# Opening of the even-layer input projection: first weight slab loaded in k-slices, with a k-outer matmul loop over four PSUM banks

A Trainium2 kernel in raw Bass, reviewed for correctness before it was run.

## The reference

~~~python
import jax, jax.numpy as jnp
from jax import lax
import numpy as np
D_MODEL = 1024
BATCH = 1
SEQ = 256
DEPTH = 2
DEC_BATCH = 8
DEC_SEQ = 1
PAST_LEN = 1024
PAGE_SIZE = 128
N_EVEN = (DEPTH + 1) // 2
N_ODD = DEPTH // 2
MIX_WIDTH = D_MODEL
CONV_CH = MIX_WIDTH // 2
CONV_GROUPS = 8
CONV_W = 3
SGU_CH = MIX_WIDTH // 2
SGU_GROUPS = 4
SGU_GROUP_CH = SGU_CH // SGU_GROUPS
CHUNK = 128
N_HEADS = 16
HEAD_DIM = MIX_WIDTH // N_HEADS
N_KV_HEADS = 4
GROUP = N_HEADS // N_KV_HEADS
ROPE_DIM = HEAD_DIM // 4
ROPE_THETA = 500000.0
IDX_HEADS = 8
IDX_DIM = 64
IDX_ROPE_DIM = IDX_DIM // 4
TOPK_MAX = 256
Q_BLOCK = 64
D_FF = 256 * ((8 * D_MODEL // 3 + 255) // 256)
N_EXPERTS = 8
TOP_K = 2
D_EXPERT = D_MODEL
ALPHA = (2 * DEPTH) ** 0.25
BETA = (8 * DEPTH) ** -0.25
LN_EPS = 1e-5
EVEN_IN = 3 * CONV_CH + 2 * SGU_CH
EVEN_SPLITS = [CONV_CH, 2 * CONV_CH, 3 * CONV_CH, 3 * CONV_CH + SGU_CH]
Q_END = N_HEADS * HEAD_DIM
K_END = Q_END + N_KV_HEADS * HEAD_DIM
V_END = K_END + N_KV_HEADS * HEAD_DIM
QI_END = V_END + IDX_HEADS * IDX_DIM
KI_END = QI_END + IDX_DIM
ODD_IN = KI_END + IDX_HEADS
ODD_SPLITS = [Q_END, K_END, V_END, QI_END, KI_END]
kernel_name = 'hybrid_conv_sgu_dsa_moe_decoder_step'
def layer_norm(x, g, b):
    xf = x.astype(jnp.float32)
    mu = jnp.mean(xf, axis=-1, keepdims=True)
    var = jnp.mean(jnp.square(xf - mu), axis=-1, keepdims=True)
    return ((xf - mu) * lax.rsqrt(var + LN_EPS) * g.astype(jnp.float32) + b.astype(jnp.float32)).astype(x.dtype)
def deepnorm(x, f, g, b):
    return layer_norm(ALPHA * x + f, g, b)
def rope_partial(x, pos, rot_dim):
    half = rot_dim // 2
    inv = ROPE_THETA ** (-jnp.arange(half, dtype=jnp.float32) / half)
    ang = pos.astype(jnp.float32)[:, None] * inv[None, :]
    cos = jnp.cos(ang)[:, None, :]
    sin = jnp.sin(ang)[:, None, :]
    xf = x.astype(jnp.float32)
    x1, x2, rest = xf[..., :half], xf[..., half:rot_dim], xf[..., rot_dim:]
    out = jnp.concatenate([x1 * cos - x2 * sin, x1 * sin + x2 * cos, rest], axis=-1)
    return out.astype(x.dtype)
def short_conv(z, prev, w):
    t = z.shape[1]
    ext = jnp.concatenate([prev.astype(z.dtype), z], axis=1)
    y = sum(w[j] * ext[:, j:j + t] for j in range(CONV_W))
    return y, ext[:, -(CONV_W - 1):]
def chunk_mix(v, w_s, b_s):
    bsz, t = v.shape[:2]
    pad = (-t) % CHUNK
    vp = jnp.pad(v, ((0, 0), (0, pad), (0, 0), (0, 0)))
    n = (t + pad) // CHUNK
    vc = vp.reshape(bsz, n, CHUNK, SGU_GROUPS, SGU_GROUP_CH)
    causal = jnp.tril(jnp.ones((CHUNK, CHUNK), dtype=bool))
    wm = jnp.where(causal[None], w_s, 0.0).astype(v.dtype)
    s = jnp.einsum('gij,bnjgc->bnigc', wm, vc) + b_s.T[None, None, :, :, None].astype(v.dtype)
    return s.reshape(bsz, n * CHUNK, SGU_GROUPS, SGU_GROUP_CH)[:, :t]
def even_mixer(x, conv_prev, w_in, conv_w, sgu_g, sgu_bn, sgu_w, sgu_b, w_out):
    bsz, t, _ = x.shape
    h = x @ w_in
    gate_b, gate_c, h_in, u, v = jnp.split(h, EVEN_SPLITS, axis=-1)
    conv_out, conv_state = short_conv(gate_c * h_in, conv_prev, conv_w)
    y_a = gate_b * conv_out
    v_n = layer_norm(v, sgu_g, sgu_bn)
    s = chunk_mix(v_n.reshape(bsz, t, SGU_GROUPS, SGU_GROUP_CH), sgu_w, sgu_b).reshape(bsz, t, SGU_CH)
    y_b = u * s
    return jnp.concatenate([y_a, y_b], axis=-1) @ w_out, conv_state, v_n
def odd_project(x, w_in, pos):
    bsz, t, _ = x.shape
    h = x @ w_in
    q, k, v, qi, ki, wi = jnp.split(h, ODD_SPLITS, axis=-1)
    q = rope_partial(q.reshape(bsz, t, N_HEADS, HEAD_DIM), pos, ROPE_DIM)
    k = rope_partial(k.reshape(bsz, t, N_KV_HEADS, HEAD_DIM), pos, ROPE_DIM)
    v = v.reshape(bsz, t, N_KV_HEADS, HEAD_DIM)
    qi = rope_partial(qi.reshape(bsz, t, IDX_HEADS, IDX_DIM), pos, IDX_ROPE_DIM)
    ki = rope_partial(ki.reshape(bsz, t, 1, IDX_DIM), pos, IDX_ROPE_DIM)[:, :, 0]
    wi = wi.astype(jnp.float32) * (IDX_HEADS ** -0.5)
    return q, k, v, qi, ki, wi
def dsa_attend(q, qi, wi, qpos, kidx, gather_kv, topk):
    bsz, tq = q.shape[:2]
    n_keys = kidx.shape[1]
    dots = jnp.einsum('bthd,bsd->bths', qi.astype(jnp.float32), kidx.astype(jnp.float32)) * (IDX_DIM ** -0.5)
    score = jnp.einsum('bth,bths->bts', wi, jax.nn.relu(dots))
    admissible = jnp.arange(n_keys)[None, None, :] <= qpos[None, :, None]
    score = jnp.where(admissible, score, -jnp.inf)
    top_val, sel = lax.top_k(score, topk)
    valid = jnp.isfinite(top_val)
    k_sel, v_sel = gather_kv(sel)
    qg = q.reshape(bsz, tq, N_KV_HEADS, GROUP, HEAD_DIM).astype(jnp.float32)
    logits = jnp.einsum('btkgd,btskd->btkgs', qg, k_sel.astype(jnp.float32)) * (HEAD_DIM ** -0.5)
    logits = jnp.where(valid[:, :, None, None, :], logits, -jnp.inf)
    p = jax.nn.softmax(logits, axis=-1)
    out = jnp.einsum('btkgs,btskd->btkgd', p, v_sel.astype(jnp.float32))
    return out.reshape(bsz, tq, N_HEADS * HEAD_DIM).astype(q.dtype)
def dsa_prompt(q, k, v, qi, ki, wi):
    bsz, t = q.shape[:2]
    topk = min(TOPK_MAX, t // 4)
    bidx = jnp.arange(bsz)[:, None, None]
    def gather(sel):
        return k[bidx, sel], v[bidx, sel]
    def block(start):
        sl = lambda a: lax.dynamic_slice_in_dim(a, start, Q_BLOCK, axis=1)
        qpos = start + jnp.arange(Q_BLOCK)
        return dsa_attend(sl(q), sl(qi), sl(wi), qpos, ki, gather, topk)
    outs = lax.map(block, jnp.arange(0, t, Q_BLOCK))
    return jnp.moveaxis(outs, 0, 1).reshape(bsz, t, N_HEADS * HEAD_DIM)
def dsa_sample(q, k, v, qi, ki, wi, ck, cv, cki, page_table):
    bsz, t = q.shape[:2]
    past = page_table.shape[1] * PAGE_SIZE
    topk = min(TOPK_MAX, (past + t) // 4)
    ki_past = cki[page_table].reshape(bsz, past, IDX_DIM)
    ki_all = jnp.concatenate([ki_past.astype(ki.dtype), ki], axis=1)
    bidx = jnp.arange(bsz)[:, None, None]
    def gather(sel):
        in_past = (sel < past)[..., None, None]
        sp = jnp.minimum(sel, past - 1)
        phys = page_table[bidx, sp // PAGE_SIZE]
        slot = sp % PAGE_SIZE
        sn = jnp.clip(sel - past, 0, t - 1)
        k_g = jnp.where(in_past, ck[phys, slot].astype(k.dtype), k[bidx, sn])
        v_g = jnp.where(in_past, cv[phys, slot].astype(v.dtype), v[bidx, sn])
        return k_g, v_g
    qpos = past + jnp.arange(t)
    return dsa_attend(q, qi, wi, qpos, ki_all, gather, topk)
def swiglu(x, w1, w3, w2):
    return (jax.nn.silu(x @ w1) * (x @ w3)) @ w2
def moe_swiglu(x, wr, br, w1, w3, w2):
    logits = (x @ wr).astype(jnp.float32) + br.astype(jnp.float32)
    top_val, top_idx = lax.top_k(logits, TOP_K)
    gates = jax.nn.softmax(top_val, axis=-1)
    combine = jnp.einsum('btk,btke->bte', gates, jax.nn.one_hot(top_idx, N_EXPERTS, dtype=jnp.float32))
    y = jnp.zeros_like(x)
    for e in range(N_EXPERTS):
        h = jax.nn.silu(x @ w1[e]) * (x @ w3[e])
        y = y + (combine[..., e:e + 1].astype(x.dtype) * h) @ w2[e]
    return y
def setup_inputs(seed: int = 0) -> dict:
    key = jax.random.key(seed)
    ks = jax.random.split(key, 32)
    nrm = lambda k, shape, s: jax.random.normal(k, shape, jnp.float32) * s
    n_pages = PAST_LEN // PAGE_SIZE
    used = DEC_BATCH * n_pages
    n_pool = used + max(1, used // 4)
    page_table = jax.random.permutation(ks[6], n_pool)[:used].reshape(DEC_BATCH, n_pages).astype(jnp.int32)
    return {
        'x_prompt': nrm(ks[0], (BATCH, SEQ, D_MODEL), 1.0),
        'x_sample': nrm(ks[1], (DEC_BATCH, DEC_SEQ, D_MODEL), 1.0),
        'cache_k': nrm(ks[2], (N_ODD, n_pool, PAGE_SIZE, N_KV_HEADS, HEAD_DIM), 1.0),
        'cache_v': nrm(ks[3], (N_ODD, n_pool, PAGE_SIZE, N_KV_HEADS, HEAD_DIM), 1.0),
        'cache_kidx': nrm(ks[4], (N_ODD, n_pool, PAGE_SIZE, IDX_DIM), 1.0),
        'state_conv': nrm(ks[5], (N_EVEN, DEC_BATCH, CONV_W - 1, CONV_CH), 1.0),
        'page_table': page_table,
        'ln1_g': 1.0 + nrm(ks[7], (DEPTH, D_MODEL), 0.05),
        'ln1_b': nrm(ks[8], (DEPTH, D_MODEL), 0.02),
        'ln2_g': 1.0 + nrm(ks[9], (DEPTH, D_MODEL), 0.05),
        'ln2_b': nrm(ks[10], (DEPTH, D_MODEL), 0.02),
        'w_in_even': nrm(ks[11], (N_EVEN, D_MODEL, EVEN_IN), D_MODEL ** -0.5),
        'conv_w': nrm(ks[12], (N_EVEN, CONV_W, CONV_CH), CONV_W ** -0.5),
        'sgu_ln_g': 1.0 + nrm(ks[13], (N_EVEN, SGU_CH), 0.05),
        'sgu_ln_b': nrm(ks[14], (N_EVEN, SGU_CH), 0.02),
        'sgu_w': nrm(ks[15], (N_EVEN, SGU_GROUPS, CHUNK, CHUNK), CHUNK ** -0.5),
        'sgu_b': 1.0 + nrm(ks[16], (N_EVEN, SGU_GROUPS, CHUNK), 0.1),
        'w_out_even': nrm(ks[17], (N_EVEN, MIX_WIDTH, D_MODEL), BETA * MIX_WIDTH ** -0.5),
        'ffn_w1': nrm(ks[18], (N_EVEN, D_MODEL, D_FF), D_MODEL ** -0.5),
        'ffn_w3': nrm(ks[19], (N_EVEN, D_MODEL, D_FF), D_MODEL ** -0.5),
        'ffn_w2': nrm(ks[20], (N_EVEN, D_FF, D_MODEL), BETA * D_FF ** -0.5),
        'w_in_odd': nrm(ks[21], (N_ODD, D_MODEL, ODD_IN), D_MODEL ** -0.5),
        'w_out_odd': nrm(ks[22], (N_ODD, N_HEADS * HEAD_DIM, D_MODEL), BETA * (N_HEADS * HEAD_DIM) ** -0.5),
        'router_w': nrm(ks[23], (N_ODD, D_MODEL, N_EXPERTS), D_MODEL ** -0.5),
        'router_b': nrm(ks[24], (N_ODD, N_EXPERTS), 0.01),
        'moe_w1': nrm(ks[25], (N_ODD, N_EXPERTS, D_MODEL, D_EXPERT), D_MODEL ** -0.5),
        'moe_w3': nrm(ks[26], (N_ODD, N_EXPERTS, D_MODEL, D_EXPERT), D_MODEL ** -0.5),
        'moe_w2': nrm(ks[27], (N_ODD, N_EXPERTS, D_EXPERT, D_MODEL), BETA * D_EXPERT ** -0.5),
    }
def reference(x_prompt, x_sample, cache_k, cache_v, cache_kidx, state_conv, page_table,
              ln1_g, ln1_b, ln2_g, ln2_b, w_in_even, conv_w, sgu_ln_g, sgu_ln_b, sgu_w, sgu_b,
              w_out_even, ffn_w1, ffn_w3, ffn_w2, w_in_odd, w_out_odd, router_w, router_b,
              moe_w1, moe_w3, moe_w2):
    bp, tp, _ = x_prompt.shape
    past = page_table.shape[1] * PAGE_SIZE
    pos_p = jnp.arange(tp)
    pos_s = past + jnp.arange(x_sample.shape[1])
    xp, xs = x_prompt, x_sample
    k_p, v_p, ki_p, conv_p = [], [], [], []
    k_s, v_s, ki_s, conv_s, chunk_s = [], [], [], [], []
    for layer in range(DEPTH):
        i = layer // 2
        if layer % 2 == 0:
            ew = (w_in_even[i], conv_w[i], sgu_ln_g[i], sgu_ln_b[i], sgu_w[i], sgu_b[i], w_out_even[i])
            zero_prev = jnp.zeros((bp, CONV_W - 1, CONV_CH), xp.dtype)
            mp, cp, _ = even_mixer(xp, zero_prev, *ew)
            ms, cs, vs = even_mixer(xs, state_conv[i], *ew)
            conv_p.append(cp)
            conv_s.append(cs)
            chunk_s.append(vs)
            xp = deepnorm(xp, mp, ln1_g[layer], ln1_b[layer])
            xs = deepnorm(xs, ms, ln1_g[layer], ln1_b[layer])
            xp = deepnorm(xp, swiglu(xp, ffn_w1[i], ffn_w3[i], ffn_w2[i]), ln2_g[layer], ln2_b[layer])
            xs = deepnorm(xs, swiglu(xs, ffn_w1[i], ffn_w3[i], ffn_w2[i]), ln2_g[layer], ln2_b[layer])
        else:
            qp, kp, vp, qip, kip, wip = odd_project(xp, w_in_odd[i], pos_p)
            ap = dsa_prompt(qp, kp, vp, qip, kip, wip) @ w_out_odd[i]
            qs, kn, vn, qis, kis, wis = odd_project(xs, w_in_odd[i], pos_s)
            a_s = dsa_sample(qs, kn, vn, qis, kis, wis, cache_k[i], cache_v[i], cache_kidx[i], page_table) @ w_out_odd[i]
            k_p.append(kp)
            v_p.append(vp)
            ki_p.append(kip)
            k_s.append(kn)
            v_s.append(vn)
            ki_s.append(kis)
            xp = deepnorm(xp, ap, ln1_g[layer], ln1_b[layer])
            xs = deepnorm(xs, a_s, ln1_g[layer], ln1_b[layer])
            mw = (router_w[i], router_b[i], moe_w1[i], moe_w3[i], moe_w2[i])
            xp = deepnorm(xp, moe_swiglu(xp, *mw), ln2_g[layer], ln2_b[layer])
            xs = deepnorm(xs, moe_swiglu(xs, *mw), ln2_g[layer], ln2_b[layer])
    y_prompt, y_sample = xp, xs
    k_prompt, v_prompt, kidx_prompt = jnp.stack(k_p), jnp.stack(v_p), jnp.stack(ki_p)
    conv_prompt = jnp.stack(conv_p)
    k_sample, v_sample, kidx_sample = jnp.stack(k_s), jnp.stack(v_s), jnp.stack(ki_s)
    conv_sample = jnp.stack(conv_s)
    chunk_v_sample = jnp.stack(chunk_s)
    return (y_prompt, y_sample, k_prompt, v_prompt, kidx_prompt, conv_prompt,
            k_sample, v_sample, kidx_sample, conv_sample, chunk_v_sample)
_drawn_inputs = setup_inputs
def setup_inputs(seed=0):
    import zlib
    import numpy as np
    out = dict(_drawn_inputs(seed))
    spreads = {}
    factors = {'sgu_ln_b': 3.013, 'router_b': 5.914}
    for name, (base, spread) in spreads.items():
        noise = np.random.default_rng([zlib.crc32(name.encode()), seed]).standard_normal(out[name].shape)
        drawn = base * np.exp(spread * noise) if base else spread * noise
        out[name] = __import__('jax').numpy.asarray(drawn.astype(out[name].dtype))
    for name, factor in factors.items():
        out[name] = (out[name] * factor).astype(out[name].dtype)
    return out
~~~

## The kernel before

This version passed the check below.

Parts that the change does not touch are left out, as marked.

~~~python
from contextlib import ExitStack
import numpy as np
import concourse.bass as bass
from concourse import mybir
F32 = mybir.dt.float32
I32 = mybir.dt.int32
U32 = mybir.dt.uint32
ALU = mybir.AluOpType
ACT = mybir.ActivationFunctionType
AX = mybir.AxisListType.X
P = 128
D = 1024
KD = D // P
TP, TS = 256, 8
T = TP + TS
CH = 512
FF = 2816
KF = FF // P
NE = 8
CAP = 96
WIDE = 128
ROUNDS = -(-(TP + TS) // CAP)
MAXP = NE + 6
PAST, PAGE = 1024, 128
NPOOL = 80
NPG = PAST // PAGE
RUN = 8
TOPK_P, TOPK_S = 64, 256
ALPHA = 4.0 ** 0.25
EPS = 1e-5
NEG = -1e30
TAKEN = -3e38
NSLOT = 6
NB = 4
V_LN1G, V_LN1B, V_LN2G, V_LN2B, V_SG, V_SB, V_CW, NVEC = 0, 16, 32, 48, 64, 68, 72, 84
QI, KI, KK, VV, QQ = 0, 4, 5, 7, 9
ROPED = [QI, QI + 1, QI + 2, QI + 3, KI, KK, KK + 1] + [QQ + c for c in range(KD)]
class Count:
    def __init__(self, sem):
        self.sem, self.base, self.k, self.phase = sem, 0, 0, 0
    def inc(self, ins, by=1):
        ins.then_inc(self.sem, by)
        self.k += by
# ... lines 44 to 51 left out
def build(nc, x_cols, cache_k, cache_v, cache_kidx, state_conv, state_cols, vec_cols, page_table,
# ... lines 53 to 57 left out
    with ctx:
        ctx.enter_context(nc.allow_non_contiguous_dma(reason="small tables and packed vectors"))
        def sb(name, shape, dt=F32):
            return ctx.enter_context(nc.sbuf_tensor(name, shape, dt))
        def sem(name):
            return ctx.enter_context(nc.semaphore(name))
# ... lines 64 to 129 left out
        ps = [ctx.enter_context(nc.psum_tensor(f"ps{i}", [P, 512], F32)) for i in range(8)]
# ... lines 131 to 143 left out
        S = [a.rearrange("p (u h s) -> p u h s", u=2, h=2)
             for a in (scr[:, 2048:3072], scr[:, 3072:4096], hT[:, 0:4, :].rearrange("p c t -> p (c t)")[:, 0:1024])]
        PT = [scr[:, a:a + 1024] for a in (4096, 5120, 0)]
# ... lines 147 to 149 left out
        X = cache[:, 0:1032]
# ... lines 151 to 154 left out
        SS = slot[1][:, 0:1032]
# ... lines 156 to 168 left out
        KT = [a.rearrange("p (g j x) -> p g j x", g=NPG, j=2) for a in places]
# ... lines 170 to 212 left out
        HT = T // 2
# ... lines 214 to 218 left out
        KH = KF // 2
# ... lines 220 to 223 left out
        down_b = [flat(yT)[:, (7 * a + 5) * HT:(7 * a + 7) * HT].rearrange("p (b t) -> p b t", b=2) for a in range(2)]
        def slab(s, k, n):
            return slot[s][:, 0:k * n].rearrange("p (k n) -> p k n", k=k)
        consts_in, even_in, idx_in = sem("consts_in"), sem("even_in"), sem("idx_in")
        x_in = [sem(f"x_in{i}") for i in range(4)]
        first_in = sem("first_in")
        slab_in = [sem(f"slab_in{s}") for s in range(NSLOT + 1)]
        pool_consts, causal_w = sem("pool_consts"), sem("causal_w")
# ... lines 232 to 261 left out
        spt_done, spt_copied, sv_done, om_done = sem("spt_done"), sem("spt_copied"), sem("sv_done"), sem("om_done")
        so_t, so_done = sem("so_t"), sem("so_done")
        route_in, route_done, gate_e = sem("route_in"), sem("route_done"), sem("gate_e")
        xt_t, xt_copied, rows_stored = sem("xt_t"), sem("xt_copied"), sem("rows_stored")
        passes_stored = sem("passes_stored")
        wr_ready, wr_t, wr_copied = sem("wr_ready"), sem("wr_t"), sem("wr_copied")
        part_read, tvar_done, tstd_done, tscale_done = sem("part_read"), sem("tvar_done"), sem("tstd_done"), sem("tscale_done")
        l_done, l_copied, xhat_done = sem("l_done"), sem("l_copied"), sem("xhat_done")
        chosen, counted, passes_ready = sem("chosen"), sem("counted"), sem("passes_ready")
        sel_ready, sel_done, sel_copied = sem("sel_ready"), sem("sel_done"), sem("sel_copied")
        xg_in, rowk_ready, gb_in = sem("xg_in"), sem("rowk_ready"), sem("gb_in")
        list_ready, xq_t, xq_copied = sem("list_ready"), sem("xq_t"), sem("xq_copied")
        k_used, m_used, w13_done, w2_done = sem("k_used"), sem("m_used"), sem("w13_done"), sem("w2_done")
        gated, h_done, h_t, h_copied, o_free = sem("gated"), sem("h_done"), sem("h_t"), sem("h_copied"), sem("o_free")
        res_in = [sem(f"res_in{t}") for t in range(3)]
        zeros_ready, rows_cleared = sem("zeros_ready"), sem("rows_cleared")
        own_ready, sum_done, lpart, lfold = sem("own_ready"), sem("sum_done"), sem("lpart"), sem("lfold")
        fvar, fstd, final_ready = sem("fvar"), sem("fstd"), sem("final_ready")
        even_stored, state_stored, kv_stored, y_stored = (
            sem("even_stored"), sem("state_stored"), sem("kv_stored"), sem("y_stored"))
        dchain, tchain = sem("dchain"), sem("tchain")
        wsum_done, tsum_done, p1_copied = sem("wsum_done"), sem("tsum_done"), sem("p1_copied")
        dsum_done, hsum_done, d1_copied, down_ready = sem("dsum_done"), sem("hsum_done"), sem("d1_copied"), sem("down_ready")
        block = ctx.enter_context(nc.Block())
        S_EIN, S_EOUT, S_UP, S_SUM = (0, 1, 2, 3, 4), (5, 0), (2, 3, 4, 1), (0, 5)
        S_DOWN, S_OIN, S_OOUT = (1, 2, 3, 4), (5, None, 1, 2, 3), (4, 5)
        NUP, PLAIN = 11, 1
        EIN_ORDER = (4, 1, 2, 3, 0)
        TURN = (4, 5, 7)
        G_EIN = 0
        MIX_ORDER = ((0, 0), (1, 0), (0, 1), (1, 1), (1, 2), (0, 2), (1, 3), (0, 3))
        G_MIX = G_EIN + 16
        G_EOUT = G_MIX + 8
        G_UP = G_EOUT + KD
        G_DOWN = G_UP + 2 * KF
        G_OIN = G_DOWN + KD
        G_OOUT = G_OIN + 18
        kdim = "(k p) n -> p k n"
        THIN = 64
        def tiles_at(i):
            return (0, 3, 6, 8, 12, 14, 16)[i] if isinstance(i, int) else 3 * i - 2
        def rows_at(i):
            return CAP * i if isinstance(i, int) and i < 4 else CAP * i + WIDE - CAP
        def home(s, i):
            return (s - (min(i, 3) if isinstance(i, int) else 3)) % (NSLOT + 1)
        def moe_slab(s, i):
            where = slot[home(s, i)][:, :] if home(s, i) < NSLOT else seventh
            if s < 4:
                return where.rearrange("p (k w n) -> p k w n", k=2, w=2)
# ... lines 311 to 327 left out
            s = down_slots(q)[u]
            ups = len([n for n in range(NUP) if S_UP[n % 4] == s])
            return slab_in[s], 16 + 32 * ups + 16 * (q // 2 + 1)
        def down_quarters(q):
            a, b = (slot[s][:, 0:KH * 2 * P].rearrange("p (k n) -> p k n", k=KH) for s in down_slots(q))
            return a[:, :, 0:P], b[:, :, 0:P], a[:, :, P:2 * P], b[:, :, P:2 * P]
        def down_sums(q):
            v = slot[S_SUM[1 - q % 2]]
            s1, s2 = (v[:, KH * P * a:KH * P * a + KH * P].rearrange("p (k n) -> p k n", k=KH) for a in range(2))
            return s1, s2, v[:, 2 * KH * P:4096].rearrange("p (k n) -> p k n", k=KH - 1), ktv[:, q % 2, 0:P]
        @block.sync
        def _(sp):
            last = [None] * NSLOT
            def slot_free(s, value):
                if last[s] is not None:
                    sp.wait_ge(group_done, last[s])
                last[s] = value
            def load(s, dst, src):
                sp.dma_start(dst, src).then_inc(slab_in[s], 16)
            w = w_in_even[0].rearrange(kdim, p=P)
            for n, (s, c) in enumerate(zip(S_EIN, EIN_ORDER)):
                slot_free(s, G_EIN + 4 * (n + 1) + (4 if n == 4 else 0))
                if n == 0:
                    v = slab(s, KD, 512)
                    for i in range(4):
                        k = slice(2 * i, 2 * i + 2)
                        sp.dma_start(xT[:, k, :], x_cols[:, k, :]).then_inc(x_in[i], 16)
                        sp.dma_start(v[:, k, 0:P], w[:, k, 512 * c:512 * c + P]).then_inc(x_in[i], 16)
                    sp.dma_start(v[:, :, P:2 * P], w[:, :, 512 * c + P:512 * c + 2 * P]).then_inc(first_in, 16)
                    load(s, v[:, :, 256:512], w[:, :, 512 * c + 256:512 * c + 512])
                else:
                    if n == 1:
                        sp.wait_ge(first_in, 16)
                    else:
                        sp.wait_ge(slab_in[S_EIN[n - 2]], 16)
                    load(s, slab(s, KD, 512), w[:, :, 512 * c:512 * c + 512])
            w = w_out_even[0].rearrange(kdim, p=P)
            for c, s in enumerate(S_EOUT):
                slot_free(s, G_EOUT + 4 * (c + 1))
                load(s, slab(s, KD, 512), w[:, :, 512 * c:512 * c + 512])
            w1, w3 = (w[0].rearrange(kdim, p=P) for w in (ffn_w1, ffn_w3))
            for n in range(NUP):
                s = S_UP[n % 4]
                slot_free(s, G_UP + 4 * (n + 1))
                a, b = up_views(s)
                load(s, a, w1[:, :, 256 * n:256 * n + 256])
                load(s, b, w3[:, :, 256 * n:256 * n + 256])
            w2 = ffn_w2[0].rearrange("(u k p) n -> p u k n", p=P, u=2)
            for q in range(4):
                for u, s in enumerate(down_slots(q)):
                    slot_free(s, G_DOWN + 2 * (q + 1))
                    load(s, slab(s, KH, 256), w2[:, u, :, 256 * q:256 * q + 256])
            last[S_SUM[1]], last[S_SUM[0]] = G_DOWN + 6, G_OIN
            sp.wait_ge(ki_stored, 16 * NPG * 4)
            for i in range(2):
                sp.wait_ge(page_stored[i], 16 * NPG * TS // 2)
            w = w_in_odd[0].rearrange(kdim, p=P)
            slot_free(S_OIN[0], G_OIN + 4)
            load(S_OIN[0], slab(S_OIN[0], KD, 512), w[:, :, 1536:2048])
            sp.dma_start(kiw[:, :, 0:64], w[:, :, 2048:2112]).then_inc(kiw_in, 16)
            sp.dma_start(kiw[:, :, 64:136], w[:, :, 2048:2120]).then_inc(kiw_in, 16)
            slot_free(S_OIN[2], G_OIN + 10)
            load(S_OIN[2], slab(S_OIN[2], KD, 512), w[:, :, 1024:1536])
            for c in range(2):
                slot_free(S_OIN[3 + c], G_OIN + 14 + 4 * c)
                if c == 1:
                    slot_free(S_SUM[0], None)
                    sp.dma_start(slot[0][:, :], ki_pages.rearrange("p b g t -> p (b g t)")).then_inc(kit_in, 16)
                v = slab(S_OIN[3 + c], KD, 512)
                for i in range(4):
                    for a in range(2):
                        src = 512 * c + 256 * a + 64 * i
                        load(S_OIN[3 + c], v[:, :, P * i + 64 * a:P * i + 64 * a + 64], w[:, :, src:src + 64])
            sp.wait_ge(down_ready, KD)
            sp.dma_start(yT[:, 0:2, :].rearrange("p c t -> p (c t)")[:, 0:512], c_mask[:, 0:512]).then_inc(mask_in, 16)
# ... lines 403 to 409 left out
            for c, s in enumerate(S_OOUT):
                slot_free(s, G_OOUT + 4 * (c + 1))
                for half in range(2):
                    v = slab(s, KD, 512)[64 * half:64 * half + 64]
                    for j in range(2):
                        src = w_out_odd[0, 512 * j + 256 * half:512 * j + 256 * half + 256, 512 * c:512 * c + 512]
                        load(s, v[:, 4 * j:4 * j + 4, :], src.rearrange("(i d) n -> d i n", d=64))
            def load_expert(s, e, i):
                if s < 4:
                    for w, src in enumerate((moe_w1[0], moe_w3[0])):
                        rows = src[bass.ds(e, 1), 256 * s:256 * s + 256, :]
                        load(home(s, i), moe_slab(s, i)[:, :, w, :], rows.rearrange("e (k p) n -> p (e k) n", p=P))
                else:
                    rows = moe_w2[0][bass.ds(e, 1), CH * (s - 4):CH * (s - 4) + CH, :]
                    load(home(s, i), moe_slab(s, i), rows.rearrange("e (k p) n -> p (e k) n", p=P))
            def used(s, i):
                if s < 3:
# ... lines 427 to 475 left out
            many = sp.value_load(npass[0:1, 0:1], min_val=1, max_val=MAXP - 7)
            sp.wait_ge(list_ready, 1)
            for i in range(2, 6):
                next_expert(i)
            with sp.Fori(6, many + 7) as i:
                next_expert(i)
            for t in range(2):
                sp.wait_ge(final_ready, t + 1)
                sp.dma_start(y_p[0, P * t:P * t + P, :], res[:, t, 0, :]).then_inc(y_stored, 16)
            sp.wait_ge(final_ready, 3)
            for j in range(4):
                sp.dma_start(y_s[:, 0, 256 * j:256 * j + 256], ys[32 * j:32 * j + 8, :]).then_inc(y_stored, 16)
            for stored, n in ((even_stored, 3), (state_stored, 1), (kv_stored, 6), (y_stored, 6)):
                sp.wait_ge(stored, 16 * n)
        @block.gpsimd
        def _(pool):
            pool.memset(ones[:], 1.0 / D).then_inc(pool_consts, 1)
            pool.memset(one8[:], 1.0).then_inc(pool_consts, 1)
            pool.iota(iota24[:], pattern=[[0, 3], [1, 8]], base=0, channel_multiplier=0,
                      allow_small_or_imprecise_dtypes=True).then_inc(pool_consts, 1)
            pool.iota(iotac[:], pattern=[[1, CAP]], base=1, channel_multiplier=0,
                      allow_small_or_imprecise_dtypes=True).then_inc(pool_consts, 1)
            pool.memset(eps[:], EPS).then_inc(pool_consts, 1)
            n = 0
            for dst, src in ((vec[:], vec_cols), (wsT, sgu_w), (stT, state_cols),
                             (flat(hT)[:, 0:512], sgu_b.rearrange("l g i -> l (g i)").to_broadcast([P, 512])),
                             (str_, state_conv[0].rearrange("b w c -> (b w) c")),
                             (w00[:, 0, :], sgu_w[0:1, :, 0].to_broadcast([P, 4])),
                             (w00[:, 1, :], sgu_b[0, :, 0:1].rearrange("g a -> a g").to_broadcast([P, 4]))):
                pool.dma_start(dst, src).then_inc(even_in, 16)
                n += 1
            assert n == 7
            pool.wait_ge(even_in, 16 * 7)
            pool.affine_select(out=wsT, in_=wsT, pattern=[[0, 4], [1, P]], compare_op=ALU.is_ge, fill=0.0,
                               base=0, channel_multiplier=-1).then_inc(causal_w, 1)
            pool.dma_start(conv_s[0, :, 0, :], str_[1:16:2, :]).then_inc(state_stored, 16)
            pool.wait_ge(slab_in[S_EIN[1]], 16)
            pool.dma_start(rope[:], c_rope.rearrange("a p t -> p a t")).then_inc(idx_in, 16)
            pool.dma_start(pick[:], c_pick[0:8, :]).then_inc(idx_in, 16)
            pool.dma_start(sg[:], c_pick[8:9, :].rearrange("a p -> p a")).then_inc(idx_in, 16)
            pool.dma_start(wrt[:], router_w[0].rearrange("(k p) e -> p k e", p=P)).then_inc(idx_in, 16)
            pool.dma_start(wrb[:], router_b).then_inc(idx_in, 16)
            pool.dma_start(comb[:], c_comb[:, 0:NE]).then_inc(idx_in, 16)
            pool.dma_start(by_rank[:], c_comb[:, NE + P:].rearrange("p (a r) -> p a r", a=3)).then_inc(idx_in, 16)
            for pg in range(NPG):
                src = page_table[:, pg:pg + 1].rearrange("b a -> a b").to_broadcast([16, TS])
                pool.dma_start(idx[16 * pg:16 * pg + 16, 0, :], src).then_inc(idx_in, 16)
            pool.dma_start(digit[:], c_digit[:, :]).then_inc(idx_in, 16)
            pool.wait_ge(idx_done, 1)
# ... lines 525 to 531 left out
            def gather_v(b):
                pool.indirect_dma_start(out=vraw[b], out_offset=None, in_=vrows,
                                        in_offset=off(0, b)).then_inc(v_in[b % 2], 16)
            def cosine(q, group):
                if q < 4:
                    pool.wait_ge(biased, 4)
                else:
                    pool.wait_ge(group_free, G_OIN + group + 1)
                if q >= 2:
                    pool.wait_ge(roped, q - 1)
# ... lines 542 to 573 left out
            def scale_probs(u, half):
                t = u // 4
                L = P * (t + 1)
# ... lines 577 to 582 left out
            for j in range(2):
                q = hT[:, QQ + 4 * j:QQ + 4 * j + 4, TP:T].rearrange("p x b -> p b x")
                for half in range(2):
                    at = slice(16 + 8 * j + 4 * half, 20 + 8 * j + 4 * half)
                    rows = slice(64 * half, 64 * half + 64)
                    ins = pool.tensor_copy(qw[rows, j, :, at], q[rows])
            ins.then_inc(qw_done, 1)
# ... lines 590 to 648 left out
        def _(pe):
            done = Count(group_done)
            loads = [Count(s) for s in slab_in]
            got = [0]
            def arrived(s, by=16):
                loads[s].k += by
                pe.wait_ge(slab_in[s], loads[s].base + loads[s].k)
            def bank():
                g = done.base + done.k
                if done.phase + done.k >= NB:
                    pe.wait_ge(group_free, g - (NB - 1))
                return ps[(done.phase + done.k) % NB]
            def group(lhs, rhs, n, m=P, ready=None, mid=None, at=4):
                out = bank()[0:m, 0:T]
                for k in range(n):
                    if mid and k == at:
                        mid()
                    if ready:
                        pe.wait_ge(*ready(k))
                    mm = pe.matmul(out, lhs(k), rhs(k), start=(k == 0), stop=(k == n - 1))
                done.inc(mm)
            def stats(c, n, src, sq, ready):
                if c == 0 and got[0]:
                    pe.wait_ge(var_done, got[0])
                pe.wait_ge(*ready)
                squares[0] += 1
                pe.wait_ge(sq_done, squares[0])
# ... lines 676 to 680 left out
            squares = [0]
            def strips(c, src, ready):
                if c == 1:
                    pe.wait_ge(var_done, got[0])
                pe.wait_ge(*ready)
                squares[0] += 2
                pe.wait_ge(sq_done, squares[0])
# ... lines 688 to 692 left out
            def totals():
# ... lines 694 to 697 left out
                pe.matmul(ps[5][:, 0:T], strip[:, 1:2].to_broadcast([P, P]), var[:], start=True,
                          stop=True).then_inc(stats_done, 1)
            def opening(blocks, raw, scaled, ready, scaled0):
                for i, lhs in enumerate(blocks):
                    out = bank()[:, 0:T + 2]
                    for k in range(KD):
                        if i == 0:
                            if k == KD - 2:
                                strips(KD - 1, raw, ready)
                            pe.wait_ge(rg_done, scaled0 + k + 1)
                        if i == 1 and k == 1:
                            totals()
                        mm = pe.matmul(out, lhs(k), scaled[:, k, :], start=(k == 0), stop=(k == KD - 1))
                    done.inc(mm)
            def turn_rows(c):
                pe.wait_ge(group_free, G_OOUT + c + 1)
                if c >= 3:
                    pe.wait_ge(xt_copied, c - 2)
                for t in range(3):
                    m = P if t < 2 else 8
                    mm = pe.transpose(ps[TURN[c % 3]][0:m, P * t:P * t + P], rT[:, c, P * t:P * t + m], ident)
                mm.then_inc(xt_t, 1)
            def router(h):
                for a in range(4):
                    mm = pe.matmul(ps[6][32 * a:32 * a + 32, 0:T], wrx[:, 4 * h + a, :], rT[:, 4 * h + a, :],
                                   start=(h == 0), stop=(h == 1))
                return mm
            x = lambda k: xT[:, k, :]
            y = lambda k: yT[:, k, :]
            for n, s in enumerate(S_EIN[0:4]):
                for j in range(4):
                    if n == 0 and j == 1:
                        pe.wait_ge(first_in, 16)
                    if j == (2 if n == 0 else 0):
                        arrived(s)
                    ready = (lambda k: (x_in[k // 2], 32)) if n == 0 and j == 0 else None
                    group(lambda k: slab(s, KD, 512)[:, k, P * j:P * j + P], x, KD, ready=ready)
                if n == 1:
                    pe.wait_ge(consts_in, 16)
                    pe.wait_ge(pool_consts, 5)
                    for c in range(4):
                        stats(c, 4, hT[:, 16:20, :], sqT, (group_free, G_EIN + c + 1))
                if n == 3:
                    pe.wait_ge(x_ready, 4)
                    for t in range(2):
                        for c in range(4):
                            mm = pe.transpose(ps[6 + t][:, P * c:P * c + P], hT[:, 16 + c, P * t:P * t + P], ident)
                    mm.then_inc(vt_done, 1)
            s = S_EIN[4]
            arrived(s)
            for n, (mix, j) in enumerate(MIX_ORDER):
                if not mix:
                    group(lambda k: slab(s, KD, 512)[:, k, P * j:P * j + P], x, KD)
                else:
                    pe.wait_ge(vt_copied, 1)
                    pe.wait_ge(causal_w, 1)
                    b = bank()
                    for t in range(2):
                        mm = pe.matmul(b[:, P * t:P * t + P], vtok[:, t, P * j:P * j + P], wsT[:, j, :],
                                       start=True, stop=True)
                    done.inc(mm)
            def tails():
                pe.wait_ge(z_done, 1)
# ... lines 761 to 767 left out
            for n, sl in enumerate(S_EOUT):
                arrived(sl)
                for j in range(4):
                    c = 4 * n + j
                    ready = (lambda k: (group_free, G_MIX + k + 1)) if c == 0 else None
                    group(lambda k: slab(sl, KD, 512)[:, mixed[k], P * j:P * j + P], lambda k: y(mixed[k]), KD,
                          ready=ready)
                    if c == 0:
                        tails()
                    if c in (2, 4, 6):
                        strips(c - 1, rT, (group_free, G_EOUT + c))
            arrived(S_UP[0], 32)
            a, b = up_views(S_UP[0])
            opening([lambda k, v=v, j=j: v[:, k, P * j:P * j + P] for j in range(2) for v in (a, b)],
# ... lines 782 to 791 left out
            for n in range(PLAIN, NUP):
                arrived(S_UP[n % 4], 32)
                for j in range(2):
                    (a11, a12, s3, a22), (s1, s2, s4) = (
# ... lines 796 to 808 left out
                    if not first:
                        done.inc(product(a[:, 2 * HT:3 * HT], s2, tsum[:, 1], 4))
                        b = bank()
                    if p == 1:
# ... lines 813 to 819 left out
                    if first:
                        pe.wait_ge(tsum_done, 2)
                        done.inc(product(a[:, 2 * HT:3 * HT], s2, tsum[:, 1], 4))
                        pe.wait_ge(tsum_done, 4)
                    product(b[:, 2 * HT:3 * HT], s3, tsum[:, 2], 4)
                    done.inc(product(b[:, 0:HT], a22, tsum[:, 3], 4))
            lo, hi = hT[:, :, 0:HT], hT[:, :, HT:T]
            for q in range(4):
                for s in down_slots(q):
                    arrived(s)
                (a11, a12, s3, a22), (s1, s2) = (
                    [lambda k, v=v: v[:, k, :] for v in vs] for vs in (down_quarters(q), down_sums(q)[0:2]))
# ... lines 832 to 845 left out
                if q == 0:
                    pe.wait_ge(hsum_done, 2)
                done.inc(product(a[:, 2 * HT:3 * HT], s2, hsum[:, 1], KH))
                if q:
                    strips(2 * q - 1, xT, (down_ready, 2 * q))
                    b = bank()
                product(third, s4, hi[:, KH:KF], KH)
# ... lines 853 to 856 left out
                product(b[:, 2 * HT:3 * HT], s3, hi[:, 0:KH], KH)
                done.inc(product(b[:, 0:HT], a22, hsum[:, 2], KH))
            pe.wait_ge(idx_in, 16 * 16)
            turned = []
            def rotate(n, g):
# ... lines 862 to 866 left out
                turned.append(n)
            def oin(w, j, m=P, ready=None, mid=None, at=4):
                group(lambda k: w[:, k, P * j:P * j + m], x, KD, m=m, ready=ready, mid=mid, at=at)
            def tally(s):
                pe.wait_ge(ge_done, s + 1)
# ... lines 872 to 874 left out
            def dots(u):
                t, c0 = u // 2, 2 * (u % 2)
                L = P * (t + 1)
                for half in range(2):
# ... lines 879 to 886 left out
                    mm.then_inc(dots_done, 1)
            wqi, wkk, wq = slab(5, KD, 512), slab(1, KD, 512), [slab(2, KD, 512), slab(3, KD, 512)]
            arrived(5)
            opening([lambda k, j=j: wqi[:, k, P * j:P * j + P] for j in range(4)], xT, rw, (down_ready, KD), KD)
            pe.wait_ge(kiw_in, 32)
            pe.wait_ge(var_done, got[0])
            oin(kiw, 0, ready=lambda k: (x_ready, 4 + KD + k + 1))
            rotate(QI, 0)
            oin(kiw, 1, m=8, mid=lambda: rotate(QI + 1, 1))
            arrived(1)
            oin(wkk, 0, mid=lambda: rotate(QI + 2, 2))
            rotate(QI + 3, 3)
# ... lines 899 to 982 left out
            def logits(u):
                t, c0 = u // 4, 2 * (u % 4)
                L = P * (t + 1)
# ... lines 986 to 1076 left out
            for n, sl in enumerate(S_OOUT):
                arrived(sl, 64)
                for j in range(4):
                    c = 4 * n + j
                    ready = (lambda k: (o_copied, 7 if k < 6 else 8)) if c == 0 else None
                    group(lambda k: slab(sl, KD, 512)[:, k, P * j:P * j + P], y, KD, ready=ready)
                    if c:
                        turn_rows(c - 1)
# ... lines 1085 to 1134 left out
            def gate_up(i, nt, cap=None):
                base, cap = tiles_at(i), cap or 32 * nt
                first = isinstance(i, int) and i == 0
                pe.wait_ge(xq_copied, 1 if first else 2 * i + 2)
                for k in range(KD):
                    if first and k == KD // 2:
                        pe.wait_ge(xq_copied, 2)
                    if k % 2 == 0:
                        arrived(home(k // 2, i), 32)
                    for t in range(nt):
                        for j in range(4):
# ... lines 1146 to 1162 left out
            def one_pass(i, nt, after):
# ... lines 1164 to 1178 left out
                rows_t(after)
                arrived(home(4, i))
                for t in range(nt):
                    for m in range(4):
# ... lines 1183 to 1185 left out
                mm.then_inc(m_used, 1)
                arrived(home(5, i))
                for t in range(nt):
                    for m in range(4, KD):
                        mm = down(t, m)
                    mm.then_inc(w2_done, 1)
            def last_pass(i):
# ... lines 1193 to 1217 left out
                pe.wait_ge(h_copied, tiles_at(i) + 2)
                arrived(home(4, i))
                for m in range(4):
                    for half in range(2):
                        mm = down(m, half)
                mm.then_inc(m_used, 1)
                arrived(home(5, i))
                for m in range(4, KD):
                    for half in range(2):
# ... lines 1227 to 1242 left out
                for j in range(4):
                    at = slice(64 * (j // 2), 64 * (j // 2) + 64)
                    mm = pe.matmul(ps[6][32 * j:32 * j + 32, 0:256], shareT[at, 2 * P:2 * P + 32],
                                   olast[at, 256 * (j % 2):256 * (j % 2) + 256], start=False, stop=True)
                mm.then_inc(sum_done, 1)
                pe.wait_ge(own_ready, 2)
                own_sum(1)
                last_sum(1)
                pe.wait_ge(lpart, 1)
                pe.matmul(ps[7][:, 16:18], fold4, lfin[:, 6:8], start=True, stop=True).then_inc(lfold, 1)
            one_pass(0, 3, CAP)
            one_pass(1, 3, THIN)
            one_pass(2, 2, WIDE)
            one_pass(3, 4, THIN)
            one_pass(4, 2, THIN)
            one_pass(5, 2, CAP)
            with pe.Fori(6, many + 6) as i:
                for s in range(NSLOT):
                    loads[home(s, i)].enter(i - 6, 32 if s < 4 else 16)
                one_pass(i, 3, CAP)
                for s in range(NSLOT):
                    loads[home(s, i)].leave(many)
            last_pass(many + 6)
        @block.scalar
        def _(act):
            act.wait_ge(first_in, 16)
            act.dma_start(square[:], c_square.rearrange("a p q -> p a q")).then_inc(consts_in, 16)
            norms, cen = [0], [0]
            def squares(n, src, ready):
                for c in range(n):
                    act.wait_ge(ready[0], ready[1] + c + 1)
                    act.activation(sqT[:, c, :], src[:, c, :], ACT.Square).then_inc(sq_done, 1)
            def open_norm(raw, scaled, ready, g, b, before=None):
                act.mul(scaled[:, :, T], vec[:, g:g + KD], -1.0)
                act.copy(scaled[:, :, T + 1], vec[:, b:b + KD])
                for c in range(KD):
                    if before:
                        before(c)
                    act.wait_ge(ready[0], ready[1] + c + 1)
                    act.activation(sqT[:, c, :], raw[:, c, :], ACT.Square).then_inc(sq_done, 1)
                    act.activation(scaled[:, c, 0:T], raw[:, c, :], ACT.Identity,
                                   scale=vec[:, g + c:g + c + 1]).then_inc(rg_done, 1)
            def norm(n, dst, src, g, b, between=None):
                norms[0] += 1
                act.wait_ge(var_done, norms[0])
                act.activation(rstd[:], var[:], ACT.Sqrt, bias=eps[:, 0:1]).then_inc(std_done, 1)
                for c in range(n):
                    cen[0] += 1
                    act.wait_ge(centred, cen[0])
                    act.activation(dst[:, c, :], src[:, c, :], ACT.Identity, scale=vec[:, g + c:g + c + 1],
# ... lines 1293 to 1320 left out
            def first_down(c):
                q = c // 2
                if c % 2 == 0:
                    act.wait_ge(group_done, G_DOWN + c + 1)
                    act.copy(down_p[q % 2], ps[(G_DOWN + c) % NB][:, 0:HT]).then_inc(d1_copied, 1)
            open_norm(xT, rw, (down_ready, 0), V_LN2G, V_LN2B, before=first_down)
            def bias_qi(i):
                act.wait_ge(fold_done, 4 + i + 1)
                act.activation(hT[:, QI + i, :], hT[:, QI + i, :], ACT.Identity,
                               bias=fc[:, 2 * i + 1:2 * i + 2]).then_inc(biased, 1)
            norm(KD, xT, xT, V_LN2G, V_LN2B)
            for i in range(4):
                bias_qi(i)
# ... lines 1334 to 1336 left out
            def relus(u):
                L = P * (u // 2 + 1)
# ... lines 1339 to 1382 left out
            def exps(u, half):
                L = P * (u // 4 + 1)
# ... lines 1385 to 1506 left out
        def _(dve):
            V = nc.vector
# ... lines 1509 to 1513 left out
            def link(ins):
                dve.wait_ge(dchain, chain.inc(ins))
            def filled(ahead=0):
                dve.wait_ge(group_done, free.base + free.k + 1 + ahead)
# ... lines 1518 to 1699 left out
            def pair_hidden(p):
                m = 2 * PLAIN + p
                dve.wait_ge(silu_done, m + 1)
                V.tensor_tensor(halves(hT[:, m, :]), halves(silu[:, m % 2, :]), second_c[p % 2],
                                ALU.mult).then_inc(hid_done, 1)
            def hidden_sums_a(k0, k1):
                dve.wait_ge(hid_done, k1)
                mark(V.tensor_tensor(hsum[:, 0, k0:k1], hi[:, k0:k1], lo[:, k0:k1], ALU.subtract))
            def hidden_sums_b(k0, k1):
                dve.wait_ge(hid_done, KH + k1)
                dve.wait_ge(dchain, chain.k)
                a = slice(KH + k0, KH + k1)
# ... lines 1712 to 1803 left out
            def weigh(u):
                t, c0 = u // 2, 2 * (u % 2)
                L = P * (t + 1)
# ... lines 1807 to 1819 left out
            def select(t, rounds):
                L = P * (t + 1)
# ... lines 1822 to 1868 left out
            def masked_logits(u):
                t = u // 4
                L = P * (t + 1)
# ... lines 1872 to 2098 left out
            tail = Count(tchain)
            then = lambda ins: dve.wait_ge(tchain, tail.inc(ins))
            def own(t):
                a, b = res[:, t, 0, :], res[:, t, 1, :]
# ... lines 2103 to 2204 left out
INPUTS = ["x_cols", "cache_k", "cache_v", "cache_kidx", "state_conv", "state_cols", "vec_cols", "page_table",
# ... lines 2206 to 2208 left out
OUTPUTS = [(1, TP, D), (TS, 1, D), (1, 1, TP, 4, 64), (1, 1, TP, 4, 64), (1, 1, TP, 64), (1, 1, 2, CH),
           (1, TS, 1, 4, 64), (1, TS, 1, 4, 64), (1, TS, 1, 64), (1, TS, 2, CH), (1, TS, 1, CH)]
def kernel(**inputs):
# ... lines 2212 to 2226 left out
    args = [nc.dram_tensor(name, a.shape, mybir.dt.from_np(a.dtype), kind="ExternalInput").ap()
            for name, a in arrays.items()]
    scratch = [nc.dram_tensor(name, shape, F32, kind="Internal").ap()
# ... lines 2230 to 2232 left out
    args += [nc.dram_tensor(f"out_{i}", shape, F32, kind="ExternalOutput").ap() for i, shape in enumerate(OUTPUTS)]
# ... lines 2234 to 2237 left out
~~~

## The change

The change lets the tensor engine start as soon as one 128-row slice of the activations and of the first `w_in_even` slab has landed. The slab and `xT` are loaded in five growing pieces listed in `FIRST`, each with its own semaphore. PE walks k on the outside and the four output blocks on the inside, one PSUM bank each. The small Pool and Activation loads and the second slab are held until most of the first slab is in, so that they do not take DMA time from it.

~~~diff
--- before.py
+++ after.py
@@ -282,8 +282,9 @@
         dchain, tchain = sem("dchain"), sem("tchain")
         wsum_done, tsum_done, p1_copied = sem("wsum_done"), sem("tsum_done"), sem("p1_copied")
         dsum_done, hsum_done, d1_copied, down_ready = sem("dsum_done"), sem("hsum_done"), sem("d1_copied"), sem("down_ready")
         block = ctx.enter_context(nc.Block())
+        FIRST = ((0, 1, first_in), (1, 2, x_in[0]), (2, 4, x_in[1]), (4, 6, x_in[2]), (6, 8, x_in[3]))
         S_EIN, S_EOUT, S_UP, S_SUM = (0, 1, 2, 3, 4), (5, 0), (2, 3, 4, 1), (0, 5)
         S_DOWN, S_OIN, S_OOUT = (1, 2, 3, 4), (5, None, 1, 2, 3), (4, 5)
         NUP, PLAIN = 11, 1
         EIN_ORDER = (4, 1, 2, 3, 0)
@@ -348,17 +349,14 @@
             for n, (s, c) in enumerate(zip(S_EIN, EIN_ORDER)):
                 slot_free(s, G_EIN + 4 * (n + 1) + (4 if n == 4 else 0))
                 if n == 0:
                     v = slab(s, KD, 512)
-                    for i in range(4):
-                        k = slice(2 * i, 2 * i + 2)
-                        sp.dma_start(xT[:, k, :], x_cols[:, k, :]).then_inc(x_in[i], 16)
-                        sp.dma_start(v[:, k, 0:P], w[:, k, 512 * c:512 * c + P]).then_inc(x_in[i], 16)
-                    sp.dma_start(v[:, :, P:2 * P], w[:, :, 512 * c + P:512 * c + 2 * P]).then_inc(first_in, 16)
-                    load(s, v[:, :, 256:512], w[:, :, 512 * c + 256:512 * c + 512])
+                    for k0, k1, landed in FIRST:
+                        sp.dma_start(xT[:, k0:k1, :], x_cols[:, k0:k1, :]).then_inc(landed, 16)
+                        sp.dma_start(v[:, k0:k1, :], w[:, k0:k1, 512 * c:512 * c + 512]).then_inc(landed, 16)
                 else:
                     if n == 1:
-                        sp.wait_ge(first_in, 16)
+                        sp.wait_ge(x_in[2], 32)
                     else:
                         sp.wait_ge(slab_in[S_EIN[n - 2]], 16)
                     load(s, slab(s, KD, 512), w[:, :, 512 * c:512 * c + 512])
             w = w_out_even[0].rearrange(kdim, p=P)
@@ -496,8 +494,9 @@
             pool.iota(iotac[:], pattern=[[1, CAP]], base=1, channel_multiplier=0,
                       allow_small_or_imprecise_dtypes=True).then_inc(pool_consts, 1)
             pool.memset(eps[:], EPS).then_inc(pool_consts, 1)
             n = 0
+            pool.wait_ge(x_in[2], 32)
             for dst, src in ((vec[:], vec_cols), (wsT, sgu_w), (stT, state_cols),
                              (flat(hT)[:, 0:512], sgu_b.rearrange("l g i -> l (g i)").to_broadcast([P, 512])),
                              (str_, state_conv[0].rearrange("b w c -> (b w) c")),
                              (w00[:, 0, :], sgu_w[0:1, :, 0].to_broadcast([P, 4])),
@@ -723,16 +722,23 @@
                                    start=(h == 0), stop=(h == 1))
                 return mm
             x = lambda k: xT[:, k, :]
             y = lambda k: yT[:, k, :]
+            def first_slab():
+                v = slab(S_EIN[0], KD, 512)
+                for k0, k1, landed in FIRST:
+                    pe.wait_ge(landed, 32)
+                    for k in range(k0, k1):
+                        for j in range(4):
+                            mm = pe.matmul(ps[j][:, 0:T], v[:, k, P * j:P * j + P], x(k), start=(k == 0), stop=(k == KD - 1))
+                            if k == KD - 1:
+                                done.inc(mm)
+            first_slab()
             for n, s in enumerate(S_EIN[0:4]):
-                for j in range(4):
-                    if n == 0 and j == 1:
-                        pe.wait_ge(first_in, 16)
-                    if j == (2 if n == 0 else 0):
-                        arrived(s)
-                    ready = (lambda k: (x_in[k // 2], 32)) if n == 0 and j == 0 else None
-                    group(lambda k: slab(s, KD, 512)[:, k, P * j:P * j + P], x, KD, ready=ready)
+                if n:
+                    arrived(s)
+                    for j in range(4):
+                        group(lambda k: slab(s, KD, 512)[:, k, P * j:P * j + P], x, KD)
                 if n == 1:
                     pe.wait_ge(consts_in, 16)
                     pe.wait_ge(pool_consts, 5)
                     for c in range(4):
@@ -1264,9 +1270,9 @@
                     loads[home(s, i)].leave(many)
             last_pass(many + 6)
         @block.scalar
         def _(act):
-            act.wait_ge(first_in, 16)
+            act.wait_ge(x_in[3], 32)
             act.dma_start(square[:], c_square.rearrange("a p q -> p a q")).then_inc(consts_in, 16)
             norms, cen = [0], [0]
             def squares(n, src, ready):
                 for c in range(n):
~~~

## The check

The check is the build for the chip, then a run in the instruction-level simulator with its race detector on. The run must end, and the outputs must be finite and agree with the reference within bounds. The ways it can end:

A. it passes
B. a data race: two accesses to the same memory (SBUF, PSUM or DRAM) that nothing orders, a PSUM bank conflict among them
C. a semaphore race: a wait that different increments can meet, or an increment or clear that is not ordered with a wait and can change what the wait sees
D. deadlock or hang: instructions wait on each other for ever, whether the build finds the cycle, the simulator stops, or the run times out
E. NaN or inf turns up in an output or on the way
F. wrong values: finite, but they differ from the reference by more than the check allows
G. a read of memory that was never written or still holds another tile's data, or an access out of bounds
H. the build refuses the kernel: no space, an operand or instruction that the hardware rules do not allow, or a check of the builder such as low-precision accumulation
I. the chip stops the program with an error

## The review, before the run

**SP waits in the `S_EIN` loop (least trust).** The old n = 0 branch ended with `load(s, v[:, :, 256:512], ...)`, and `load` does `.then_inc(slab_in[s], 16)`. That was the only increment of `slab_in[0]` in this phase. The new branch increments only `landed`, which is `first_in` or `x_in[0..3]`, so `slab_in[0]` stays at 0.

The rest of the loop, with `S_EIN = (0, 1, 2, 3, 4)`:
- n = 1 takes the edited wait, `sp.wait_ge(x_in[2], 32)`. Both DMAs of the piece (4, 6) post 16, so it passes, and slot 1 is loaded.
- n = 2 takes the untouched `sp.wait_ge(slab_in[S_EIN[n - 2]], 16)`. Here `S_EIN[0]` is 0, so SP waits for `slab_in[0] >= 16`.

The next increment of `slab_in[0]` is the `S_EOUT` load into slot 0 (c = 1). SP issues it later in the same instruction stream, behind this wait. `load` is local to the SP block, and the Pool and Activation DMAs shown post to other semaphores. No shown code on another engine can raise `slab_in[0]` in this phase.

PE then finishes `first_slab()`, the four groups of n = 1 and the `stats` work, as far as the other engines feed it. It stops at `arrived(2)`, which needs `slab_in[2] >= 16`, and that load is the one SP holds back. Pool passes `slab_in[S_EIN[1]]` but later needs the stalled chain. No output is completed.

**PE's count of slab arrivals.** PE no longer calls `arrived(0)` for n = 0, so `loads[0]` starts 16 lower, matching the missing increment. The consumer count was adapted; SP's pacing wait was not. The absolute count `16 + 32 * ups + 16 * (q // 2 + 1)` concerns the down slots, from `S_DOWN = (1, 2, 3, 4)`. Each of those still receives its 16 here, so it would be right.

**Semaphores of the pieces.** Each `landed` receives two DMAs of 16, and PE waits with `pe.wait_ge(landed, 32)`. The Trainium skill's "DMA: Bandwidth & Descriptors" says only the full count shows that the data landed, and 32 is the full count of both. The visible waits for `first_in >= 16` in SP, PE and Activation have all been replaced. The new waits on `x_in[2]` and `x_in[3]` are also for 32.

**PSUM.** `first_slab` keeps four accumulation groups open, in `ps[0]` to `ps[3]`. The Trainium skill's "PSUM — Partial Sum Buffer" limits a start flag's clearing to one bank and its written quadrants, so four separate banks do not disturb one another. Each output is 264 fp32 columns, within the 512 of a bank.

**Group counts.** At k = 7 `done.inc(mm)` runs for j = 0..3, giving `group_done` = 4 in bank order. The following `bank()` sees `done.k = 4`, waits for `group_free >= 1` and returns `ps[0]`. The readers' order is preserved.

**Shapes and coverage.** `FIRST` covers k = 0..1, 1..2, 2..4, 4..6, 6..8 without gap or overlap. `v[:, k0:k1, :]` and `w[:, k0:k1, 512 * c:512 * c + 512]` are both [128, k1−k0, 512]. Every slice of x and weights is written before PE reads it.

**Slot reuse.** `last[0]` is 4 after n = 0, so the later slot-0 load would wait for all four groups. That is safe, though never reached.

**Pool and Activation delays.** `pool.wait_ge(x_in[2], 32)` and `act.wait_ge(x_in[3], 32)` depend only on SP DMAs issued before any SP block, so neither closes a cycle. They only postpone loads whose consumers wait on `even_in` or `consts_in`.

**Numerics.** Each group still sums k = 0..7 in order, so values would not change.

Chances: A 2%, B 1%, C 1%, D 94%, E 0%, F 1%, G 0%, H 1%, I 0%.

Forecast: D

## The result

The version deadlocked.

~~~text
DeadlockException: Deadlock detected!
simulate(): machine quiescent with 25 timeline(s) still parked — deadlock:
  core 0 I-1081: parked on SemWait { wait: SyncWait { sync_type: semaphore, id: 110, ant_name: Some("slab_in2"), wait_mode: sem_ge_imm, wait_value: Some(16), wait_reg: None }, receive_overhead_ns: 12 }
  core 0 I-4886: parked on SemWait { wait: SyncWait { sync_type: semaphore, id: 118, ant_name: Some("group_free"), wait_mode: sem_ge_imm, wait_value: Some(25), wait_reg: None }, receive_overhead_ns: 8 }
  core 0 I-4887: parked on DeviceAcquire { device: Engine { engine: Activation, component: WAIT_STAGE }, role: OTHER, parts: DeviceParts { mask: 65535, mode: 0 } }
  core 0 I-4889: parked on DeviceAcquire { device: Engine { engine: Activation, component: WAIT_STAGE }, role: OTHER, parts: DeviceParts { mask: 65535, mode: 0 } }
  core 0 I-4890: parked on DeviceAcquire { device: Engine { engine: Activation, component: WAIT_STAGE }, role: OTHER, parts: DeviceParts { mask: 65535, mode: 0 } }
  core 0 I-4892: parked on DeviceAcquire { device: Engine { engine: Activation, component: WAIT_STAGE }, role: OTHER, parts: DeviceParts { mask: 65535, mode: 0 } }
  core 0 I-4893: parked on DeviceAcquire { device: Engine { engine: Activation, component: WAIT_STAGE }, role: OTHER, parts: DeviceParts { mask: 65535, mode: 0 } }
  core 0 I-4895: parked on DeviceAcquire { device: Engine { engine: Activation, component: WAIT_STAGE }, role: OTHER, parts: DeviceParts { mask: 65535, mode: 0 } }
  core 0 I-4896: parked on DeviceAcquire { device: Engine { engine: Activation, component: WAIT_STAGE }, role: OTHER, parts: DeviceParts { mask: 65535, mode: 0 } }
  core 0 I-4898: parked on DeviceAcquire { device: Engine { engine: Activation, component: WAIT_STAGE }, role: OTHER, parts: DeviceParts { mask: 65535, mode: 0 } }
  core 0 I-4904: parked on DeviceAcquire { device: Engine { engine: Activation, component: ISSUE_QUEUE }, role: OTHER, parts: DeviceParts { mask: 65535, mode: 0 } }
  core 0 I-521: parked on SemWait { wait: SyncWait { sync_type: semaphore, id: 118, ant_name: Some("group_free"), wait_mode: sem_ge_imm, wait_value: Some(24), wait_reg: None }, receive_overhead_ns: 8 }
  core 0 I-5533: parked on SemWait { wait: SyncWait { sync_type: semaphore, id: 117, ant_name: Some("group_done"), wait_mode: sem_ge_imm, wait_value: Some(9), wait_reg: None }, receive_overhead_ns: 7 }
  core 0 I-5534: parked on DeviceAcquire { device: Engine { engine: DVE, component: WAIT_STAGE }, role: OTHER
~~~

## The repair

A later version passed the same check. Against the failing version:

~~~diff
--- before.py
+++ after.py
@@ -351,19 +351,19 @@
                 if n == 0:
                     v = slab(s, KD, 512)
                     for k0, k1, landed in FIRST:
                         sp.dma_start(xT[:, k0:k1, :], x_cols[:, k0:k1, :]).then_inc(landed, 16)
                         sp.dma_start(v[:, k0:k1, :], w[:, k0:k1, 512 * c:512 * c + 512]).then_inc(landed, 16)
                 else:
                     if n == 1:
                         sp.wait_ge(x_in[2], 32)
                     else:
-                        sp.wait_ge(slab_in[S_EIN[n - 2]], 16)
+                        sp.wait_ge(*((x_in[3], 32) if n == 2 else (slab_in[S_EIN[n - 2]], 16)))
                     load(s, slab(s, KD, 512), w[:, :, 512 * c:512 * c + 512])
             w = w_out_even[0].rearrange(kdim, p=P)
             for c, s in enumerate(S_EOUT):
                 slot_free(s, G_EOUT + 4 * (c + 1))
                 load(s, slab(s, KD, 512), w[:, :, 512 * c:512 * c + 512])
             w1, w3 = (w[0].rearrange(kdim, p=P) for w in (ffn_w1, ffn_w3))
             for n in range(NUP):
                 s = S_UP[n % 4]
                 slot_free(s, G_UP + 4 * (n + 1))
~~~

## Why

**The fault.** The failing version moved the first slab's completion signals to other semaphores and left one reader of the old signal in place. Before the change, the n = 0 branch in SP ended with `load(s, v[:, :, 256:512], ...)`, and `load` adds 16 to `slab_in[s]`. The new branch posts both DMAs of each piece to `landed`, which is `first_in` or one of `x_in[0]` to `x_in[3]`. `slab_in[0]` therefore stays at 0 while the projection slabs are being loaded.

**Waiter and holder in SP's code order:**
1. n = 0 issues ten DMAs, all to the `landed` semaphores.
2. n = 1 waits on `sp.wait_ge(x_in[2], 32)`, which two DMAs of 16 satisfy, and loads slot 1.
3. n = 2 waits on `sp.wait_ge(slab_in[S_EIN[n - 2]], 16)`. `S_EIN[0]` is 0, so this is `slab_in[0] >= 16`.
4. The next `load` into slot 0 stands later, in the `S_EOUT` loop (c = 1).

SP runs these in order, so the increment in step 4 lies behind the wait in step 3. SP waits for its own later instruction, and slot 2 is never loaded.

**How the message follows.** PE completes four groups in `first_slab()` and four for n = 1, which brings `group_done` to 8. At n = 2 it calls `arrived(2)`, its first wait on that slab, for 16. This matches I-1081, parked on `slab_in2` with wait value 16. I-5533 is parked on `group_done` with wait value 9, the first group that cannot run. The `group_free` waits at 24 and 25 lie further downstream, since too few groups are ever produced and drained. The Activation `WAIT_STAGE` and `ISSUE_QUEUE` entries are instructions queued in a stalled engine.

The printed list breaks off before all 25 timelines are shown, and SP's own park on `slab_in[0]` is not among them. It is inferred from the code. `slot_free(2, ...)` waits for nothing, because `last[2]` is still `None`. The `slab_in[0]` wait is then the only wait between the loads of slot 1 and slot 2.

**The repair.** One line changes. At n = 2 SP now waits on `(x_in[3], 32)`; for n = 3 and 4 it keeps `slab_in[S_EIN[n - 2]]`, that is slots 1 and 2, whose loads post there. `x_in[3]` receives two increments of 16 from the piece (6, 8), both issued at n = 0, so the wait can always be met. It also keeps the pacing: the third slab is requested once the last piece of the first has landed. This removes the unreachable wait and weakens no check.

Restoring an increment of `slab_in[0]` alone would not be equivalent. PE no longer calls `arrived(0)` for the first slab, so its later `S_EOUT` wait for 16 could be met before that load landed (not run).

**No part in the fault.** `first_slab()` and its four banks, the table `FIRST`, and the new Pool and Activation waits on `x_in[2]` and `x_in[3]` are unchanged by the repair, and that version passed. The evidence does not show whether the new load order is faster, nor which engine owns I-521.

## On a chip

It would hang on a chip as well: SP would wait on a semaphore whose next increment stands behind that wait in its own instruction stream, and the execute would run into its timeout. This rests on the code and on the Trainium skill's "Debugging Trainium Hangs", which names unsatisfiable semaphore waits as a cause of hangs.

## The review in hindsight

The review was right in both letter and cause. The deciding step was to list every increment of `slab_in[0]` after the edit, evaluate `S_EIN[n - 2]` at n = 2, and find the next increment behind the wait in the same instruction stream. It also named the place where PE would stop, `arrived(2)`, and the tool shows that wait with value 16.

Noting that PE's count had been adapted while SP's pacing wait had not was useful. It separated the two consumers of one semaphore and pointed at the one left behind.

Its claims that the banks, the group counts and the new Pool and Activation waits were safe are borne out by the repaired version, which keeps all of them and passes.

## What to carry to other kernels

When a change moves a DMA's completion to another semaphore, list every wait on the old semaphore across all engines, including pacing waits in the issuing engine that guard no data. Evaluate computed indices such as `slab_in[S_EIN[n - 2]]` with real numbers, because the index of the affected semaphore does not appear in the line. For each wait, check that enough increments come from instructions that can run before it; in straight-line code, an increment that stands behind the wait in the same engine's stream cannot satisfy it.
